# A change to a kernel

A Trainium2 kernel in raw Bass. Each change is traced through the code before it is run; then its result is given, and at the end why.

## The inputs

From the reference program:

~~~python
D_MODEL = 2048
BATCH = 1
SEQ = 256
DEPTH = 1
HEAD_DIM = 128
NSA_HEADS = 8
NSA_KV_HEADS = 2
CMP_LEN = 32
CMP_STRIDE = 16
CMP_HIDDEN = 2 * HEAD_DIM
SEL_BLOCK = 64
SEL_TOP_N = 16
NSA_WINDOW = 512
NSA_Q_CHUNK = 64
SWA_HEADS = 8
SWA_KV_HEADS = 2
SWA_WINDOW = 128
MOBA_HEADS = 8
MOBA_KV_HEADS = 2
MOBA_BLOCK = 256
MOBA_TOP_K = 3
MOBA_Q_CHUNK = 16
BAND_BLOCK = 128
N_BUCKETS = 32
BUCKET_MAX_DIST = 128
TOTAL_HEADS = NSA_HEADS + SWA_HEADS + MOBA_HEADS
N_BRANCHES = 3
MIX_WIDTH = NSA_HEADS * HEAD_DIM
D_FF = 4 * D_MODEL
RMS_EPS = 1e-6
NEG_INF = -1e30
FORCE_SCORE = 1e30
TINY = 1e-30
SPLIT_POINTS = tuple(int(v) for v in np.cumsum(SPLIT_SIZES)[:-1])
D_IN = sum(SPLIT_SIZES)
MEM_LEN = 256
EPS = 1e-6
POOL_WINDOWS = (2, 4, 8, 16)
POOL_GROUP_DIM = D_MODEL // 8
POOL_DIM = POOL_GROUP_DIM * len(POOL_WINDOWS)
HGRN_DK = 128
HGRN_DV = 128
HGRN_HEADS = D_MODEL // 256
HGRN_DIM = HGRN_HEADS * HGRN_DK
MIX_DIM = POOL_DIM + HGRN_DIM
IN_DIM = POOL_DIM + 4 * HGRN_DIM
def setup_inputs(seed=0):
    out = dict(first_inputs(seed))
    for name, value in second_inputs(seed + 1).items():
        if name != "x":
            out[name + "_2"] = value
    return out
def setup_inputs(seed=0):
    import zlib
    import numpy as np
    out = dict(_drawn_inputs(seed))
    spreads = {}
    factors = {'cmp_pos': 2.849,
     'swa_sinks': 8.0,
     'norm_mix': 7.232,
     'pool_scale_2': 3.863,
     'hgrn_norm_2': 8.0,
     'norm_xattn_2': 6.613,
     'norm_mem_2': 4.675,
     'norm_final_2': 7.973,
     'norm_mlp': 3.277,
     'norm_ffn_2': 8.0}
    for name, (base, spread) in spreads.items():
        noise = np.random.default_rng([zlib.crc32(name.encode()), seed]).standard_normal(out[name].shape)
        drawn = base * np.exp(spread * noise) if base else spread * noise
        out[name] = jnp.asarray(drawn.astype(out[name].dtype))
    for name, factor in factors.items():
        out[name] = (out[name] * factor).astype(out[name].dtype)
    return out
~~~

## The kernel

This version passes the check below. Parts that the changes do not touch are left out, as marked.

~~~python
from contextlib import ExitStack, contextmanager
import itertools
import math
import numpy as np
import concourse.bass as bass
from concourse import mybir
from concourse.alu_op_type import AluOpType as ALU
F32 = mybir.dt.float32
F32R = mybir.dt.float32r
U32 = mybir.dt.uint32
I32 = mybir.dt.int32
ACT = mybir.ActivationFunctionType
AX = mybir.AxisListType
ENG = mybir.EngineType
P = 128
D = 2048
S = 256
NH = S // P
# ... lines 19 to 30 left out
HALF = P // 2
# ... lines 32 to 42 left out
    def now(self):
        if Count.loop and Count.loop[1].get(self.name):
            it, per = Count.loop
            return it * per[self.name] + (self.n + self.used)
        return self.n + self.used
    def inc(self, instruction, by=1):
        instruction.then_inc(self.h, by)
        if Count.loop:
            assert self.name in Count.loop[1], self.name
            self.used += by
        else:
            self.n += by
        return self.now()
# ... lines 56 to 65 left out
def build(nc, a, out):
    ctx = ExitStack()
    with ctx:
        def sb(name, shape, dt=F32):
# ... lines 70 to 74 left out
        counts = []
        pe, act, dve, pool, sp = nc.tensor, nc.scalar, nc.vector, nc.gpsimd, nc.sync
# ... lines 77 to 79 left out
        X = sb("X", [P, NH, D])
        Y = sb("Y", [P, NH * D])
        IDENT = sb("IDENT", [P, P])
# ... lines 83 to 86 left out
        SMALL = sb("SMALL", [P, 512])
        FULL = sb("FULL", [P, 1], I32)
# ... lines 89 to 96 left out
        PS = ctx.enter_context(nc.psum_tensor("PS", [P, 8, 512], F32))
# ... lines 98 to 113 left out
        ld = [count(f"ld{i}") for i in range(6)]
# ... lines 115 to 118 left out
        s_act = count("s_act")
        s_dve = count("s_dve")
        s_pool = count("s_pool")
        s_pe = count("s_pe")
# ... lines 123 to 138 left out
        def A(i):
            return s_act.inc(i)
        def V(i):
            return s_dve.inc(i)
        def T(i):
            return s_pe.inc(i)
        OWN_SLOTS = 2 * RAW_SLOTS
        def stream_load(plan, beside):
            b = 0
            for passes, tiles in plan:
                def body(it, base, n=2 * len(tiles)):
                    for k, (w, index) in enumerate(tiles):
# ... lines 151 to 154 left out
                        if first - RAW_SLOTS in plain:
                            sp.wait_ge(pe_done, first - RAW_SLOTS + 2 + HL_SLOTS)
                        else:
                            sp.wait_ge(lo_done, it * n + (RAW_SLOTS + splits(first - RAW_SLOTS + 2)))
                        src = w[bass.ds(index(it), 1)].rearrange("t p n -> p (t n)")
                        sp.dma_start(RAW[:, slot:slot + 2, :].rearrange("p s n -> p (s n)"), src).then_inc(raw_in[slot // 2], 16)
# ... lines 161 to 168 left out
        def stream_experts(plan, ring):
            b = experts
            for passes, tiles in plan:
                n = 2 * len(tiles)
                assert n % WIDE_SLOTS == 0
                for it in range(passes):
                    for k, (w, index) in enumerate(tiles):
                        slot = (b - experts) % WIDE_SLOTS
                        if b - experts < RAW_SLOTS:
                            sp.wait_ge(lo_done, splits(b) + 2)
                        elif b - experts == RAW_SLOTS:
                            sp.wait_ge(pe_done, experts + HL_SLOTS)
                        elif b - experts == OWN_SLOTS:
                            sp.wait_ge(s_pe.h, state["routed"])
                        elif b - experts >= WIDE_SLOTS:
                            sp.wait_ge(lo_done, splits(b) + 2 + RAW_SLOTS - WIDE_SLOTS)
                        src = w[index(it)]
                        sp.dma_start(ring(slot, 2), src).then_inc(wide_in[slot // 2], 16)
# ... lines 187 to 196 left out
        at = {"b": 0, "stage": 0, "split_to": experts}
        ring = {"now": {"raw": lambda k: RAW[:, k, :], "in": raw_in, "slots": RAW_SLOTS, "from": 0, "hi": HI, "lo": LO, "pieces": HL_SLOTS, "lead": LEAD}}
        def split(b, it=0, per=0):
# ... lines 200 to 205 left out
            act.activation(r["hi"][:, hl, :], r["raw"](k), ACT.Copy).then_inc(hi_done, 1)
            dve.wait_ge(hi_done, it * per + (splits(b) + 1))
            dve.tensor_tensor(r["lo"][:, hl, :], r["raw"](k), r["hi"][:, hl, :].bitcast(F32), ALU.subtract).then_inc(lo_done, 1)
        class Stage:
# ... lines 210 to 217 left out
            def gemm(self, blocks, kt0, pair, cols=W512, m=P, lhs=None, hooks={}, ready=None, part=None, x=(XH, XL)):
# ... lines 219 to 222 left out
                for j in range(blocks):
# ... lines 224 to 226 left out
                    if ready is not None:
                        pe.wait_ge(s_lo.h, ready[j])
# ... lines 229 to 250 left out
        bank_free = [1, 1, 1, 1]
        def transpose_split(src, nk, kt0, gain=None, banks=(4, 5, 6, 7), j0=0, x=(XH, XL)):
            for j in range(j0, nk, 2):
                i = banks[(j // 2) % len(banks)]
                if bank_free[i - 4] is not None:
                    pe.wait_ge(s_lo.h, bank_free[i - 4])
# ... lines 257 to 281 left out
        def first_unit(gain, kt0=0, then={}, scaled=None):
            ready, marks = {}, {}
# ... lines 284 to 310 left out
        def rsqrt(out_, v, width):
            t = V(dve.reciprocal(out_, v))
            act.wait_ge(s_dve.h, t)
            t = A(act.activation(out_, out_, ACT.Sqrt))
            dve.wait_ge(s_act.h, t)
            sq = SMALL[:, 480:480 + width]
# ... lines 317 to 320 left out
            dve.tensor_scalar(sq, sq, -0.5, 1.5, ALU.mult, ALU.add)
# ... lines 322 to 324 left out
        R1ST, R2ND = SMALL[:, 468:470], SMALL[:, 470:472]
        def square_sums(src, ready=None):
            ss = SMALL[:, 464:466]
            t = V(dve.drain())
            act.wait_ge(s_dve.h, t)
            if ready:
                for e in (act, dve):
                    e.wait_ge(*ready)
            t = A(act.activation(Y3[:, 0, :], src[:, 0, :], ACT.Square, accum_out=ss[:, 0:1]))
            dve.tensor_tensor_reduce(Y3[:, 1, :], src[:, 1, :], src[:, 1, :], 1.0, 0.0, ALU.mult, ALU.add, ss[:, 1:2])
            dve.drain()
            dve.wait_ge(s_act.h, t)
# ... lines 337 to 350 stand in the diff
                ins = act.activation(o, X[:, h, cols], ACT.Square, accum_out=SUMS[:, 0, h, c:c + 1])
            A(ins)
        def factors_of_x(twice=False, for_act=True):
            n = 4 if twice else 2
            ss, v = SMALL[:, 464:464 + n], SMALL[:, 472:472 + n]
            dve.wait_ge(s_act.h, s_act.now())
            dve.tensor_reduce(ss, SMALL[:, 448:448 + 4 * n].rearrange("p (w c) -> p w c", c=4), AX.X, ALU.add)
            dve.drain()
            dve.tensor_scalar(v[:, 0:2], ss[:, 0:2], 1.0 / D, EPS, ALU.mult, ALU.add)
            dve.drain()
            if twice:
# ... lines 362 to 365 left out
                dve.tensor_scalar(v[:, 2:4], v[:, 2:4], 1.0 / D, EPS, ALU.mult, ALU.add)
                dve.drain()
            rsqrt(SMALL[:, 468:468 + n], v, n)
            if twice:
                dve.tensor_tensor(R2ND, R2ND, R1ST, ALU.mult)
            t = V(dve.drain())
            if for_act:
                act.wait_ge(s_dve.h, t)
        def pe_after_both():
            pe.wait_ge(s_dve.h, s_dve.now())
            pe.wait_ge(s_act.h, s_act.now())
        STAGE = work("stage", 0, 2048, 2)
        def store(pair, ready, slot, dst, func=ACT.Copy, r=None):
            act.wait_ge(pe_done, ready)
# ... lines 380 to 385 left out
        def add_to_x(pair, ready, cols):
            dve.wait_ge(pe_done, ready)
# ... lines 388 to 407 left out
        def fence():
            marks = [A(act.drain()), V(dve.drain()), T(pe.drain())]
            for e in (act, dve, pe):
                for s, t in zip((s_act, s_dve, s_pe), marks):
                    e.wait_ge(s.h, t)
# ... lines 413 to 418 left out
        def input_rows(c):
            t = slice(c * 512, (c + 1) * 512)
            sp.dma_start(X[:, :, t], a["x"][0].rearrange("(h p) n -> p h n", p=P)[:, :, t]).then_inc(x_in[c], 16)
        stream_load(plan[:-2], input_rows)
        for e in (act, dve, pe):
            e.wait_ge(ld[2].h, ld[2].now())
# ... lines 425 to 429 left out
        def bias_table():
            pe.wait_ge(sw[0].h, sw[0].now())
            t = T(pe.matmul(PS[0:24, 3, :], REL, OH, start=True, stop=True))
            dve.wait_ge(s_pe.h, t)
# ... lines 434 to 452 left out
        def gate_weights():
            act.wait_ge(sw[2].h, sw[2].now())
            t = A(act.activation(SWH[:, :], SW, ACT.Copy))
            dve.wait_ge(s_act.h, t)
# ... lines 457 to 475 left out
        dve.wait_ge(ld[0].h, ld[0].now())
# ... lines 477 to 489 left out
        SEL = Y[:, 4040:4072]
# ... lines 491 to 502 left out
        def compress_in(w):
            pe.wait_ge(ld[1].h, ld_c)
# ... lines 505 to 508 left out
            dve.wait_ge(s_pe.h, t)
            dve.tensor_copy(KTC, PS[:, 6 + w, :])
            dve.drain()
            dve.wait_ge(ld[4].h, ld[4].now())
# ... lines 513 to 524 left out
            xc_done[w] = V(dve.drain())
# ... lines 526 to 551 left out
        def compress_products(s, w, part):
            bank = 2 + 2 * w
# ... lines 554 to 575 left out
        def compress_T(w):
# ... lines 577 to 579 left out
            act.wait_ge(s_pe.h, T(mm))
            A(act.activation(HCT[:, :, 0:NC2], PS[:, 7, 0:64].rearrange("p (k c) -> p k c", k=2)[:, :, 0:NC2],
                             ACT.Gelu_apprx_tanh))
        def compress_out(w):
            pe.wait_ge(s_act.h, s_act.now())
            pe.wait_ge(s_dve.h, s_dve.now())
            if w == 0:
# ... lines 587 to 589 left out
                dve.wait_ge(s_pe.h, t)
                V(dve.tensor_copy(KC[:, :, 0:N_CMP], PS[:, 6, 0:NC2].rearrange("p (g c) -> p g c", g=2)))
            else:
# ... lines 593 to 597 left out
                dve.wait_ge(s_pe.h, t)
# ... lines 599 to 607 left out
        def cmp_bias():
# ... lines 609 to 615 left out
            V(dve.drain())
        def cmp_load(g):
            act.wait_ge(s_pe.h, s_pe.now())
            ld[1].inc(act.dma_start(AQ, cols_of(PROJ, 512 * g)), 16)
        def cmp_q(g):
            pe.wait_ge(ld[1].h, ld[1].now())
            pe.wait_ge(s_act.h, s_act.now())
# ... lines 623 to 627 left out
            act.wait_ge(s_pe.h, t)
            A(act.activation(CQT[:, 4 * g:4 * g + 4, :].rearrange("p i n -> p (i n)"),
                             PS[:, 4:6, :].rearrange("p a n -> p (a n)"), ACT.Copy))
        def cmp_logits():
            pe.wait_ge(s_act.h, s_act.now())
# ... lines 633 to 639 left out
            dve.wait_ge(s_pe.h, t)
# ... lines 641 to 647 left out
        def cmp_softmax():
            act.wait_ge(s_dve.h, s_dve.now())
            t = A(act.activation(CL, CL, ACT.Exp))
            dve.wait_ge(s_act.h, t)
# ... lines 652 to 708 left out
        def attend(n):
# ... lines 710 to 716 left out
            def transposes():
                if nsa:
                    pe.wait_ge(a_nsa.h, 128)
                    pe.wait_ge(s_act.h, state["ready"][0])
                    pe.wait_ge(s_dve.h, state["ready"][1])
# ... lines 722 to 735 left out
            def logits():
# ... lines 737 to 886 left out
        for it in range(2):
            s = Stage()
            for cc in range(2):
# ... lines 890 to 894 left out
                for m in range(3):
# ... lines 896 to 900 left out
                    dve.wait_ge(ld[2].h, gl)
# ... lines 902 to 910 left out
                    merged[c] = s_dve.h, V(dve.drain())
# ... lines 912 to 945 left out
        def hidden_T(t):
            pe.wait_ge(s_act.h, t)
# ... lines 948 to 952 left out
        FG = work("fg", 8192, 2048)
# ... lines 954 to 969 left out
        dve.wait_ge(ld[0].h, ld[0].now())
        s = Stage()
        gained, y_ready = {}, {}
        squares = work("squares", 0, 2048).rearrange("p (w h n) -> p w h n", w=2, h=2)
# ... lines 974 to 996 left out
        def mem_T(j):
            if j == 0:
                pe.wait_ge(ld[1].h, ld[1].now())
# ... lines 1000 to 1042 left out
        def pool_mean(c):
# ... lines 1044 to 1050 left out
            pe.wait_ge(s_act.h, s_act.now())
            for h in range(NH):
                mm = pe.matmul(PS[:, 4 + c % 2, 0:S], PU[:, h, c * P:(c + 1) * P], BAND[:, c // 2, h, :], start=h == 0, stop=h == 1)
            act.wait_ge(s_pe.h, T(mm))
            A(act.activation(PP[:, c, :], PS[:, 4 + c % 2, 0:S], ACT.Copy))
        def pool_mix(c):
            pe.wait_ge(s_act.h, s_act.now())
# ... lines 1058 to 1063 left out
            dve.wait_ge(m_mixH.h, m_mixH.inc(act.activation(XH[:, 16 + c, :], PS[:, 6 + c % 2, 0:S], ACT.Copy, scale=PSC[:, c:c + 1])))
# ... lines 1065 to 1069 left out
        def first_load():
            act.wait_ge(s_pe.h, pool_read)
# ... lines 1072 to 1096 left out
        V(dve.drain())
        levels = [32, 16, 8, 4, 2, 1, 0, 64, 128]
        q_gates = ld[1].now()
        for g in range(2):
            q_ps, f_ps = (PS[:, b:b + 2, :].rearrange("p a n -> p (a n)") for b in (4, 6))
            def loads():
                act.wait_ge(s_pe.h, s_pe.now())
# ... lines 1104 to 1106 left out
            def transposes():
                pe.wait_ge(ld[1].h, q_gates if g == 0 else ld[1].now())
# ... lines 1109 to 1116 left out
                act.wait_ge(s_pe.h, T(mm))
# ... lines 1118 to 1120 left out
            def forget():
                dve.wait_ge(s_act.h, s_act.now())
# ... lines 1123 to 1130 left out
            def log_sum():
                act.wait_ge(s_dve.h, s_dve.now())
                dve.wait_ge(s_act.h, A(act.activation(EE[0], AA, ACT.Ln)))
# ... lines 1134 to 1139 left out
                V(dve.drain())
            def blocks_of(H, *v):
                return [x.rearrange("p (b n) -> p b n", n=2 * H) for x in v]
            def exponents(n):
# ... lines 1144 to 1154 left out
                dve.wait_ge(s_pe.h, s_pe.now())
                dve.tensor_tensor(ev_[:, :, H:2 * H], av[:, :, H:2 * H], ref, ALU.subtract)
                act.wait_ge(s_dve.h, V(dve.tensor_tensor(ev_[:, :, 0:H], ref, av[:, :, 0:H], ALU.subtract)))
                A(act.activation(e, e, ACT.Exp))
            exp_done = {}
            def factors(n):
# ... lines 1161 to 1164 left out
                dve.wait_ge(s_act.h, exp_done[n])
# ... lines 1166 to 1185 left out
            def masked(n):
                H = levels[n]
                b = 4 if n % 2 == 0 else 6
                dve.wait_ge(s_pe.h, exp_done[n, "p"])
# ... lines 1190 to 1198 left out
            def out_products():
                pe.wait_ge(s_dve.h, s_dve.now())
                pe.wait_ge(ld[1].h, ld[1].now())
# ... lines 1202 to 1208 left out
            def out_squares():
                act.wait_ge(s_pe.h, s_pe.now())
                A(act.activation(EE[1], PS[:, 4:6, :].rearrange("p a n -> p (a n)"), ACT.Square))
                act.wait_ge(ld[2].h, ld[2].now())
                A(act.activation(EE[0], qff, ACT.Sigmoid))
            def out_norm():
                dve.wait_ge(s_act.h, s_act.now())
                dve.wait_ge(ld[2].h, ld[2].now())
# ... lines 1217 to 1220 left out
            def out_gate():
# ... lines 1222 to 1227 left out
                V(dve.drain())
# ... lines 1229 to 1288 left out
        def cross(u):
            def query(pair, ready):
                act.wait_ge(pe_done, ready)
# ... lines 1292 to 1349 left out
            def result():
                pe.wait_ge(m_head.h, u + 1)
                bank_free[:] = [s_lo.now()] * 4
# ... lines 1353 to 1361 left out
                add_to_x(c % 2, s.gemm(2, 16 + 4 * u, c % 2, hooks=hk), slice(c * 512, (c + 1) * 512))
                if after:
                    after(c)
            s.end()
# ... lines 1366 to 1371 stand in the diff
            ld[0].inc(act.dma_start(TRI, a["tri"]), 16)
            ld[0].inc(act.dma_start(IOTA, a["iota"][0].partition_broadcast(P)), 16)
            dve.wait_ge(s_tp.h, s_tp.now())
            dve.memset(ONES, 1.0)
# ... lines 1376 to 1378 left out
        m_tlo = Count(ctx, nc, "m_tlo", 0)
        x_final, x_T, pe_read = {}, {}, {}
        def router_weights():
            dve.wait_ge(sw[2].h, sw[2].now())
            w = SW[:, 0:DK * 20].rearrange("p (k n) -> p k n", n=20)
            t = V(dve.tensor_tensor(w, w, GAIN[:, 5, :].unsqueeze(2).to_broadcast([P, DK, 20]), ALU.mult))
# ... lines 1385 to 1390 stand in the diff
            x_T[c] = transpose_split(X, 4 * c + 4, 16, banks=(4, 5), j0=4 * c)
        def router_part(c):
            if c == 0:
                pe.wait_ge(m_router.h, 1)
# ... lines 1395 to 1403 left out
        def token_hi(c):
            t = slice(c * 512, (c + 1) * 512)
            act.wait_ge(*x_final[c])
            m_thi.inc(act.activation(HTOK[0][:, :, t], X[:, :, t], ACT.Copy))
        def token_lo(c):
            t = slice(c * 512, (c + 1) * 512)
            dve.wait_ge(m_thi.h, c + 1)
            m_tlo.inc(dve.tensor_tensor(HTOK[1][:, :, t], X[:, :, t], HTOK[0][:, :, t].bitcast(F32), ALU.subtract))
        def routed_T(c):
# ... lines 1413 to 1415 left out
            column_sums(c, squares=SQUARES)
# ... lines 1417 to 1419 left out
        def finish_chunk(c):
            x_final[c] = ev[c % 2].h, ev[c % 2].now()
        result = None
        for u in range(heads):
# ... lines 1424 to 1429 left out
            extra = dict(hooks={**hooks, **({0: result} if result else {})})
# ... lines 1431 to 1434 left out
        bank_free[:] = [s_lo.now()] * 4
        queries_read = at["b"] - 24 + HL_SLOTS
        act.wait_ge(pe_done, queries_read)
        parts = {}
        for c in range(3):
# ... lines 1440 to 1457 stand in the diff
            act.wait_ge(x.h, x.now())
        all_stored()
        work_memory.close()
        upper_memory.close()
        WIDE = sb("WIDE", [P, WIDE_SLOTS, BLK])
        def ring_at(slot, n=1):
            first = (slot + RAW_SLOTS) % WIDE_SLOTS
            return WIDE[:, first:first + n, :].rearrange("p s n -> p (s n)")
# ... lines 1466 to 1517 stand in the diff
            t = A(act.activation(WB, WB, ACT.Exp))
            dve.wait_ge(s_act.h, t)
            dve.tensor_reduce(PG, E4, AX.X, ALU.add)
            dve.tensor_scalar(T1, WB, 1.0, None, ALU.add)
            dve.drain()
            dve.reciprocal(PG, PG)
            dve.reciprocal(T1, T1)
# ... lines 1525 to 1554 stand in the diff
        GT = ROUNDED[:, 0:512].rearrange("p (x n) -> p x n", x=2)
        G2 = ROUNDED[:, 512:1024].rearrange("p (h n) -> p h n", h=2)
        YH, YL = (ROUNDED[:, c:c + 1024].rearrange("p (b n) -> p b n", b=2) for c in (1024, 2048))
        SIG, HID, HIDT = (Y[:, c:c + 512] for c in (0, 512, 1024))
        G1 = Y[:, 1536:1792].rearrange("p (h n) -> p h n", h=2)
        CW = SMALL[:, 288:290]
        m_rs = Count(ctx, nc, "m_rs", 0)
        m_rsC = Count(ctx, nc, "m_rsC", 0)
        m_pick = Count(ctx, nc, "m_pick", 0)
        m_gath = Count(ctx, nc, "m_gath", 0)
        m_slots = Count(ctx, nc, "m_slots", 0)
# ... lines 1566 to 1575 left out
        m_add = Count(ctx, nc, "m_add", 0)
        def pick(g):
            if g:
                dve.wait_ge(m_gath.h, m_gath.now())
            for h in range(NH):
# ... lines 1581 to 1587 stand in the diff
            if u == 1:
                pe.wait_ge(m_rowsC.h, m_rowsC.now())
                pe.wait_ge(m_rsC.h, g + 1)
            if u >= 2:
                pe.wait_ge(m_slots.h, 4 * g + u - 1)
# ... lines 1593 to 1598 stand in the diff
                    for h in range(NH):
# ... lines 1600 to 1619 stand in the diff
            for x in range(2):
                for h in range(NH):
                    ins = dve.tensor_scalar(G1[:, h, x * HALF:(x + 1) * HALF], IOTA[:, 0:HALF],
                                            SLOT[:, h, 2 * p + x:2 * p + x + 1], None, ALU.is_equal)
            m_rows.inc(ins)
        def rows_T(p):
            pe.wait_ge(m_rows.h, m_rows.now())
            pe.wait_ge(m_slots.h, m_slots.now())
# ... lines 1628 to 1631 left out
            for h in range(NH):
                pe.transpose(PS[:, 7, h * P:(h + 1) * P], G1[:, h, :], IDENT[:, :])
            for h in range(NH):
                mm = pe.matmul(PS[:, 7, 256:258], G1[:, h, :], COMB[:, h, 2 * p:2 * p + 2], start=h == 0, stop=h == 1)
# ... lines 1636 to 1639 left out
            act.activation(GT[:, p % 2, :], PS[:, 7, 0:256], ACT.Copy)
            act.activation(CW[0:HALF, p % 2:p % 2 + 1], PS[0:HALF, 7, 256:257], ACT.Copy)
            m_rowsC.inc(act.activation(CW[HALF:P, p % 2:p % 2 + 1], PS[HALF:P, 7, 257:258], ACT.Copy))
# ... lines 1643 to 1648 left out
        def two_products(b, bank, lhs, first, last):
            w = [tile_pair(b, 0), tile_pair(b, 1)]
            for q in range(4):
                for x in range(2):
                    mm = pe.matmul(PS[x * HALF:(x + 1) * HALF, bank, :], lhs(q, x), w[x][:, q, :],
# ... lines 1654 to 1658 left out
        def expert_pair(p):
            g, base = p // 2, experts + 48 * p
            def slots(t):
                return lambda q, x: XS[:, 4 * t + q, (2 * (p % 2) + x) * HALF:(2 * (p % 2) + x + 1) * HALF]
            rows(p)
            if p % 2 and g < 3:
                pick(g + 1)
            if p:
                pe.wait_ge(m_hid.h, m_hid.now())
            for m in range(2):
# ... lines 1669 to 1675 stand in the diff
                    two_products(base + 16 * m + 4 * t, m, slots(t), t == 0, t == 3)
                    if p and m == 0 and t == 0:
                        scatter(4 * p - 1)
                    if m == 0 and t == 3:
                        if p == 0:
# ... lines 1681 to 1696 left out
            pe.wait_ge(m_slots.h, m_slots.now())
            for k in range(4):
                mm = pe.transpose(PS[:, 6, k * P:(k + 1) * P], HID[:, k * P:(k + 1) * P], IDENT[:, :])
# ... lines 1700 to 1702 left out
            for c in range(4):
# ... lines 1704 to 1711 left out
                dve.wait_ge(m_yh.h, m_yh.inc(act.activation(yh, ps, ACT.Copy, scale=cw)))
# ... lines 1713 to 1718 left out
        def last_columns(c):
            column_sums(c)
            if c == 0:
                dve.wait_ge(ld[3].h, ld[3].now())
            else:
                t = slice((c - 1) * 512, c * 512)
                dve.wait_ge(s_act.h, squared[c - 1])
                dve.tensor_tensor(X[:, :, t], X[:, :, t], FG[:, t].unsqueeze(1).to_broadcast([P, 2, 512]), ALU.mult)
            squared[c] = s_act.now()
        squared = {}
        def scatter(n, after=None):
# ... lines 1730 to 1732 left out
            if n == 0:
                pe.wait_ge(m_slots.h, 4)
# ... lines 1735 to 1737 left out
                for part, y in enumerate((YH, YL)):
                    mm = pe.matmul(PS[:, 4 + h, :], GT[:, p % 2, h * P:(h + 1) * P], y[:, c % 2, :], start=part == 0, stop=part == 1)
            dve.wait_ge(m_out.h, m_out.inc(mm))
            x = X[:, :, c * 512:(c + 1) * 512]
            m_add.inc(dve.tensor_tensor(x, PS[:, 4:6, :], x, ALU.add))
# ... lines 1743 to 1749 stand in the diff
            factors_of_x()
            for c in (0, 3, 1, 2):
                t = slice(c * 512, (c + 1) * 512)
                for h in range(NH):
                    o, r = X[:, h, t], R1ST[:, h:h + 1]
                    if c < 2:
                        ins = act.activation(o, o, ACT.Copy, scale=r)
                    elif c == 2:
                        ins = dve.tensor_scalar(o, o, r, None, ALU.mult)
                    else:
                        ins = dve.scalar_tensor_tensor(out=o, in0=o, scalar=r, in1=FG[:, t], op0=ALU.mult, op1=ALU.mult)
                if c < 2:
                    sp.wait_ge(s_act.h, A(ins))
                else:
                    sp.wait_ge(s_dve.h, V(ins))
                st[0].inc(sp.dma_start(out[0, :, t].rearrange("(h p) n -> p h n", p=P), X[:, :, t]), 16)
        pair_memory.close()
        with ExitStack() as dense_memory:
            HB = Y[:, 0:1024].rearrange("p (h n) -> p h n", h=2)
            SG = Y[:, 1024:2048]
            HIDDEN = tuple(dense_memory.enter_context(nc.sbuf_tensor(n, [P, 8, S], F32R)) for n in ("HIDDEN_H", "HIDDEN_L"))
            HI2, LO2 = (dense_memory.enter_context(nc.sbuf_tensor(n, [P, 2, BLK], F32R)) for n in ("HI2", "LO2"))
            def expert_hidden(e, gate, up):
# ... lines 1773 to 1775 left out
                dve.wait_ge(s_act.h, t)
# ... lines 1777 to 1785 left out
                return V(dve.drain())
            def expert_T(t, kt0):
                pe.wait_ge(s_dve.h, t)
                bank_free[0] = bank_free[1] = s_lo.now()
# ... lines 1790 to 1802 left out
                    add_to_x(c % 2, s.gemm(4, 0, c % 2, x=HIDDEN), slice(c * 512, (c + 1) * 512))
            with nc.Else():
                for c in counts:
                    c.n = at_branch[0][c.name]
# ... lines 1807 to 1816 stand in the diff
                    hooks[j]()
                pe.wait_ge(s_lo.h, ready[7])
                weights()
                with loop(N_EXP // 2 - 1, {"ev0": 3, "ev1": 3, "ev2": 1, "ev3": 1, "s_act": 2, "s_dve": 2, "s_tp": 4, "s_hi": 4, "s_lo": 4}) as it:
# ... lines 1821 to 1826 left out
                fence()
                for c in range(4):
                    column_sums(c)
                fence()
                factors_of_x()
                dve.wait_ge(ld[3].h, ld[3].now())
                for q in range(4):
                    c = slice(q * 512, (q + 1) * 512)
                    for h in range(NH):
                        ins = dve.scalar_tensor_tensor(out=X[:, h, c], in0=X[:, h, c], scalar=R1ST[:, h:h + 1], in1=FG[:, c],
                                                       op0=ALU.mult, op1=ALU.mult)
                    act.wait_ge(s_dve.h, V(ins))
                    st[0].inc(act.dma_start(out[0, :, c].rearrange("(h p) n -> p h n", p=P), X[:, :, c]), 16)
# ... lines 1840 to 1842 left out
def make_plan(a):
# ... lines 1844 to 1875 left out
    for passes, first in ((N_EXP // 2 - 1, 0), (1, N_EXP // 2 - 1)):
        pair = []
        for w, j, x in itertools.product(("w_gate_2", "w_up_2", "w_down_2"), range(4), range(2)):
            pair.append((a[w], lambda it, j=j, x=x, first=first: (it + first) * 8 + (4 * x + j)))
        plan.append((passes, pair))
    return plan
def constants():
    dist = np.arange(512) - 256
    n = np.maximum(dist, 0)
    ratio = np.log(np.maximum(n, 1).astype(np.float32) / np.float32(16)) / np.float32(math.log(128 / 16))
    large = np.minimum(16 + (ratio * 16).astype(np.int32), 31)
    bucket = np.where(n < 16, n, large)
    onehot = np.zeros((34, 512), np.float32)
    onehot[bucket, np.arange(512)] = 1.0
    onehot[:32, dist < 0] = 0.0
    onehot[32] = dist < 0
    onehot[33] = dist >= 128
    onehot = np.ascontiguousarray(onehot[:, ::-1])
    maskrows = np.zeros((2, 24), np.float32)
    maskrows[0] = NEG
    maskrows[1, 8:16] = NEG
    t, s = np.arange(S)[None, :], np.arange(S)[:, None]
    band = np.stack([((t - s >= 0) & (t - s < w)) / np.minimum(t + 1, w) - (t == s) for w in (2, 4, 8, 16)]).astype(np.float32)
    q, k = np.arange(P)[None, :], np.arange(P)[:, None]
    levels = [(q // (2 * h) == k // (2 * h)) & (k % (2 * h) < h) & (q % (2 * h) >= h) for h in (64, 32, 16, 8, 4, 2, 1)]
# ... lines 1901 to 1907 stand in the diff
def tiled(w, rows=W512, cols=W512):
    w = np.asarray(w)
    w = w.reshape(-1, w.shape[-2] // rows, rows // P, P, w.shape[-1] // cols, cols)
    return w.transpose(0, 4, 1, 3, 2, 5).reshape(-1, P, rows // P * cols)
# ... lines 1912 to 1915 left out
LAYOUT["cmp_pos"] = lambda v: np.asarray(v)[0].transpose(0, 2, 1)
def kernel(**inputs):
# ... lines 1918 to 1921 left out
    inputs["xattn_wkv"] = np.concatenate([np.asarray(inputs.pop(n))[0] for n in ("xattn_wk_2", "xattn_wv_2")], axis=1)
    w_in = np.asarray(inputs["w_in"])[0]
    inputs["w_in_gates"] = w_in[:, 2560:2584]
    inputs["w_in"] = np.concatenate([w_in[:, :2560], w_in[:, 2584:]], axis=1)
    inputs["gains"] = np.concatenate([by_feature(inputs.pop(g)) for g in (
        "norm_mix", "norm_mlp", "norm_mix_2", "norm_xattn_2", "norm_mem_2", "norm_ffn_2")], axis=1)
    for name, value in {**inputs, **constants()}.items():
        v = np.ascontiguousarray(LAYOUT.get(name, np.asarray)(value))
# ... lines 1930 to 1935 left out
~~~

## The check

Each version is built for the chip and then run in the instruction-level simulator with its race detector on. The run must end, and the outputs must be finite and agree with the reference within bounds. A version can fail by a data race, a semaphore race, a deadlock, NaN or inf, wrong values, a read of memory that it has not written, or a refusal by the build. The simulator fills memory that was never written with NaN and refuses most reads of bytes that still belong to an earlier tile.

## Change 1, to the kernel above

~~~diff
--- before.py
+++ after.py
@@ -337,14 +337,18 @@
             rstd(ss, R1ST, SMALL[:, 466:468], D, 2)
             act.wait_ge(s_dve.h, V(dve.drain()))
         SUMS = SMALL[:, 448:464].rearrange("p (w h c) -> p w h c", w=2, h=2)
-        def column_sums(c, squares=None):
+        def column_sums(c, squares=None, ready=None):
             cols = slice(c * 512, (c + 1) * 512)
-            t = V(dve.drain())
+            if ready is None:
+                t = V(dve.drain())
             if c == 0:
                 act.activation(SMALL[:, 500:501], IDENT[:, 0:1], ACT.Sqrt)
             if c == 0 and squares is None:
                 act.wait_ge(s_lo.h, s_lo.now())
-            act.wait_ge(s_dve.h, t)
+            if ready is None:
+                act.wait_ge(s_dve.h, t)
+            else:
+                act.wait_ge(*ready)
             act.drain()
             for h in range(NH):
                 o = PS[:, 6 + h, :] if squares is None else squares[:, h, :]
@@ -1366,6 +1370,7 @@
         TRI, ONES, IOTA = (Y[:, c:c + P] for c in (2304, 2432, 2560))
         SQUARES = Y[:, 0:1024].rearrange("p (h n) -> p h n", h=2)
         RANK = SMALL[:, 40:44]
+        RESET = Y[:, 2688:2720]
         def routing_tables():
             act.wait_ge(s_tp.h, s_tp.now())
             ld[0].inc(act.dma_start(RANK, a["rank"][0].partition_broadcast(P)), 16)
@@ -1385,6 +1390,8 @@
             act.wait_ge(s_dve.h, t)
             t = A(act.activation(SWH[:, 0:DK * 20], SW[:, 0:DK * 20], ACT.Copy))
             dve.wait_ge(s_act.h, t)
+            dve.wait_ge(ld[0].h, ld[0].now())
+            dve.tensor_scalar(RESET.rearrange("p (g n) -> p g n", n=4), RANK.unsqueeze(1).to_broadcast([P, 8, 4]), 3.5, None, ALU.is_lt)
             m_router.inc(dve.tensor_tensor(SWL[:, 0:DK * 20], SW[:, 0:DK * 20], SWH[:, 0:DK * 20].bitcast(F32), ALU.subtract))
         def rows_T_of_x(c):
             pe.wait_ge(*x_final[c])
@@ -1440,18 +1447,24 @@
             parts[2 * c + 2] = lambda c=c: routed_T(c)
             parts[2 * c + 3] = lambda c=c: chunk_router(c)
         add_head(3, parts, finish_chunk)
+        def keep_on(n):
+            for _ in range(n):
+                pe.matmul(PS[:, 0, 0:P], IDENT[:, :], IDENT[:, :], start=True, stop=True)
         rows_T_of_x(3)
-        token_lo(2)
-        column_sums(3, squares=SQUARES)
+        column_sums(3, squares=SQUARES, ready=x_final[3])
         factors_of_x(for_act=False)
+        keep_on(6)
         mm = router_part(3)
         state["routed"] = T(mm)
         act.wait_ge(s_pe.h, state["routed"])
         LOGT = SMALL[0:20, 192:448]
-        pe.wait_ge(s_act.h, A(act.activation(LOGT, PS[0:20, 7, 0:S], ACT.Copy)))
+        logits_out = A(act.activation(LOGT, PS[0:20, 7, 0:S], ACT.Copy))
+        keep_on(3)
+        pe.wait_ge(s_act.h, logits_out)
         for h in range(NH):
             mm = pe.transpose(PS[:, 7, h * 20:(h + 1) * 20], LOGT[:, h * P:(h + 1) * P], IDENT[0:20, 0:20])
         logits_T = T(mm)
+        keep_on(14)
         token_hi(3)
         bank_free[:] = [s_lo.now()] * 4
         for x in (s_act, s_dve, s_pe):
@@ -1466,52 +1479,64 @@
         FG = sb("FINAL", [P, 2048])[:, :]
         stream_experts(plan[-2:], ring_at)
         COMB = GATE[:, :, 0:16]
-        LGT = SMALL[:, 0:40].rearrange("p (h n) -> p h n", h=2)
-        OHG = SMALL[:, 56:64].rearrange("p (h n) -> p h n", h=2)
-        E4 = SMALL[:, 64:72].rearrange("p (h n) -> p h n", h=2)
+        GROUPS, E4, OHG, CG = (SMALL[:, c:c + 8].rearrange("p (h n) -> p h n", h=2) for c in (0, 64, 56, 24))
+        BEST1, BEST2 = SMALL[:, 8:16], SMALL[:, 16:24]
         T1, T2, PG, WB, TG, R1 = (SMALL[:, 72 + 2 * i:74 + 2 * i] for i in range(6))
-        SEL, O1, O2, CHOSEN = (SMALL[:, c:c + 32].rearrange("p (h n) -> p h n", h=2) for c in (192, 224, 256, 128))
+        SEL, SEL2, O1, O2, COUNT, OG1, OG2, CHOSEN = (SMALL[:, c:c + 32] for c in (192, 224, 256, 292, 324, 356, 388, 128))
         SLOT = SMALL[:, 160:192].rearrange("p (h n) -> p h n", h=2)
         dve.wait_ge(ld[0].h, ld[0].now())
         pe.wait_ge(ld[0].h, ld[0].now())
         dve.wait_ge(s_pe.h, logits_T)
-        dve.tensor_tensor(LGT, PS[:, 7, 0:40].rearrange("p (h n) -> p h n", h=2), R1ST.unsqueeze(2).to_broadcast([P, 2, 20]), ALU.mult)
+        logits = PS[:, 7, 0:40].rearrange("p (h n) -> p h n", h=2)
+        def by_half(v):
+            return v.rearrange("p (h n) -> p h n", h=2)
+        def by_group(v):
+            return v.rearrange("p (g n) -> p g n", n=4)
+        def wide(v, n):
+            return v.unsqueeze(2).to_broadcast([P, v.shape[1], n])
+        groups = OHG.rearrange("p h n -> p (h n)")
+        group_counts = CG.rearrange("p h n -> p (h n)")
+        dve.tensor_tensor(by_half(SEL), logits[:, :, 4:20], wide(R1ST, 16), ALU.mult)
+        dve.tensor_tensor(GROUPS, logits[:, :, 0:4], wide(R1ST, 4), ALU.mult)
         dve.drain()
-        def wide(v, n):
-            return v.unsqueeze(2).to_broadcast([P, 2, n])
-        def first_max(x, top, onehot, n):
-            rank = RANK.unsqueeze(1).to_broadcast([P, n // 2, 4])
-            by4 = onehot.rearrange("p h (j k) -> p (h j) k", k=4)
-            dve.tensor_reduce(top, x, AX.X, ALU.max)
-            dve.drain()
-            dve.tensor_tensor(onehot, x, wide(top, n), ALU.is_equal)
-            dve.drain()
-            dve.tensor_tensor(by4, by4, rank, ALU.mult)
-            dve.drain()
-            dve.tensor_reduce(R1, onehot, AX.X, ALU.max)
-            dve.drain()
-            dve.tensor_tensor(onehot, onehot, wide(R1, n), ALU.is_equal)
-            dve.drain()
-        grp = LGT[:, :, 0:4]
-        first_max(grp, TG, OHG, 4)
-        dve.tensor_scalar(E4, OHG, 1e38, -1e38, ALU.mult, ALU.add)
+        dve.tensor_reduce(BEST1, by_group(SEL), AX.X, ALU.max)
+        dve.tensor_reduce(TG, GROUPS, AX.X, ALU.max)
         dve.drain()
-        for h in range(NH):
-            dve.tensor_tensor(SEL[:, h, :].rearrange("p (j k) -> p j k", k=4), LGT[:, h, 4:20].rearrange("p (j k) -> p j k", k=4),
-                              E4[:, h, :].unsqueeze(2).to_broadcast([P, 4, 4]), ALU.add)
+        dve.tensor_tensor(by_group(O1), by_group(SEL), wide(BEST1, 4), ALU.is_equal)
+        dve.tensor_tensor(OHG, GROUPS, wide(TG, 4), ALU.is_equal)
         dve.drain()
-        first_max(SEL, T1, O1, 16)
-        dve.scalar_tensor_tensor(out=SEL, in0=O1, scalar=-3e38, in1=SEL, op0=ALU.mult, op1=ALU.add)
+        dve.tensor_tensor_scan(COUNT, RESET, O1, 0.0, ALU.mult, ALU.add)
+        dve.tensor_tensor_scan(group_counts, RESET[:, 0:8], groups, 0.0, ALU.mult, ALU.add)
         dve.drain()
-        first_max(SEL, T2, O2, 16)
-        chosen = V(dve.tensor_tensor(CHOSEN, O1, O2, ALU.add))
-        token_lo(3)
+        dve.scalar_tensor_tensor(out=O1, in0=COUNT, scalar=1.0, in1=O1, op0=ALU.is_equal, op1=ALU.mult)
+        dve.scalar_tensor_tensor(out=groups, in0=group_counts, scalar=1.0, in1=groups, op0=ALU.is_equal, op1=ALU.mult)
+        dve.drain()
+        dve.scalar_tensor_tensor(out=SEL2, in0=O1, scalar=-3e38, in1=SEL, op0=ALU.mult, op1=ALU.add)
+        dve.tensor_tensor(by_group(OG1), by_group(O1), wide(groups, 4), ALU.mult)
+        dve.drain()
+        dve.tensor_reduce(BEST2, by_group(SEL2), AX.X, ALU.max)
+        dve.drain()
+        dve.tensor_tensor(by_group(O2), by_group(SEL2), wide(BEST2, 4), ALU.is_equal)
+        dve.drain()
+        dve.tensor_tensor_scan(COUNT, RESET, O2, 0.0, ALU.mult, ALU.add)
+        dve.tensor_tensor(by_group(OG2), by_group(O2), wide(groups, 4), ALU.mult)
+        dve.drain()
+        dve.scalar_tensor_tensor(out=OG2, in0=COUNT, scalar=1.0, in1=OG2, op0=ALU.is_equal, op1=ALU.mult)
+        dve.drain()
+        chosen = V(dve.tensor_tensor(CHOSEN, OG1, OG2, ALU.add))
         RB, RR = Y[:, 1792:2048], Y[:, 2048:2304].rearrange("p (h n) -> p h n", h=2)
         for h in range(NH):
-            dve.tensor_scalar(RR[:, h, :], ONES, R1ST[:, h:h + 1], None, ALU.mult)
+            ins = dve.tensor_scalar(RR[:, h, :], ONES, R1ST[:, h:h + 1], None, ALU.mult)
+        factors_spread = V(ins)
         def weights():
             dve.drain()
-            dve.tensor_tensor(E4, grp, wide(TG, 4), ALU.subtract)
+            dve.tensor_tensor(BEST1, BEST1, groups, ALU.mult)
+            dve.tensor_tensor(BEST2, BEST2, groups, ALU.mult)
+            dve.drain()
+            dve.tensor_reduce(T1, by_half(BEST1), AX.X, ALU.add)
+            dve.tensor_reduce(T2, by_half(BEST2), AX.X, ALU.add)
+            dve.drain()
+            dve.tensor_tensor(E4, GROUPS, wide(TG, 4), ALU.subtract)
             t = V(dve.tensor_tensor(WB, T2, T1, ALU.subtract))
             act.wait_ge(s_dve.h, t)
             A(act.activation(E4, E4, ACT.Exp))
@@ -1525,30 +1550,22 @@
             dve.drain()
             dve.tensor_tensor(T2, WB, T1, ALU.mult)
             dve.drain()
-            dve.tensor_tensor(O1, O1, wide(T1, 16), ALU.mult)
-            dve.tensor_tensor(O2, O2, wide(T2, 16), ALU.mult)
-            dve.drain()
-            dve.tensor_tensor(O1, O1, O2, ALU.add)
-            dve.drain()
-            dve.tensor_tensor(COMB, O1, wide(PG, 16), ALU.mult)
+            dve.tensor_tensor(by_half(OG1), by_half(OG1), wide(T1, 16), ALU.mult)
+            dve.tensor_tensor(by_half(OG2), by_half(OG2), wide(T2, 16), ALU.mult)
+            dve.drain()
+            dve.tensor_tensor(OG1, OG1, OG2, ALU.add)
+            dve.drain()
+            dve.tensor_tensor(COMB, by_half(OG1), wide(PG, 16), ALU.mult)
             V(dve.drain())
         pe.wait_ge(s_dve.h, chosen)
-        pe.matmul(PS[:, 6, 0:32], TRI, CHOSEN.rearrange("p h n -> p (h n)"), start=True, stop=False)
-        pe.matmul(PS[:, 6, 16:32], ONES, CHOSEN[:, 0, :], start=False, stop=True)
-        pe.matmul(PS[:, 6, 32:48], ONES, CHOSEN[:, 0, :], start=True, stop=False)
-        t = T(pe.matmul(PS[:, 6, 32:48], ONES, CHOSEN[:, 1, :], start=False, stop=True))
-        dve.wait_ge(s_pe.h, t)
-        dve.tensor_tensor(SLOT, PS[:, 6, 0:32].rearrange("p (h n) -> p h n", h=2), CHOSEN, ALU.mult)
-        dve.tensor_reduce(R1[:, 0:1], PS[:, 6, 32:48], AX.X, ALU.max)
+        pe.matmul(PS[:, 6, 0:32], TRI, CHOSEN, start=True, stop=False)
+        numbered = T(pe.matmul(PS[:, 6, 16:32], ONES, CHOSEN[:, 0:16], start=False, stop=True))
+        pe.matmul(PS[:, 6, 32:48], ONES, CHOSEN[:, 0:16], start=True, stop=False)
+        counted = T(pe.matmul(PS[:, 6, 32:48], ONES, CHOSEN[:, 16:32], start=False, stop=True))
+        keep_on(5)
+        dve.wait_ge(s_pe.h, numbered)
+        dve.tensor_tensor(SLOT, PS[:, 6, 0:32].rearrange("p (h n) -> p h n", h=2), by_half(CHOSEN), ALU.mult)
         dve.drain()
-        dve.tensor_scalar(SLOT, SLOT, -1.0, None, ALU.add)
-        dve.tensor_scalar(FULL[:, :], R1[:, 0:1], HALF + 0.5, None, ALU.is_gt)
-        fence()
-        for e in (pool, sp):
-            e.wait_ge(s_dve.h, s_dve.now())
-        ld[3].inc(act.dma_start(FG, a["norm_final_2"].partition_broadcast(P)), 16)
-        full = nc.values_load(FULL[0:1, 0:1], min_val=0, max_val=1)
-        at_branch = {c.name: c.n for c in counts}, dict(at), list(bank_free)
         pair_memory = ExitStack()
         XS = pair_memory.enter_context(nc.sbuf_tensor("XS", [P, DK, 256], F32))
         ROUNDED = pair_memory.enter_context(nc.sbuf_tensor("ROUNDED", [P, 3072], F32R))
@@ -1581,7 +1598,7 @@
                 ins = dve.tensor_tensor(G2[:, h, :].rearrange("p (x n) -> p x n", x=4), IOTA[:, 0:HALF].unsqueeze(1).to_broadcast([P, 4, HALF]),
                                         SLOT[:, h, 4 * g:4 * g + 4].unsqueeze(2).to_broadcast([P, 4, HALF]), ALU.is_equal)
             m_pick.inc(ins)
-        def gather(g, u):
+        def gather_products(g, u):
             bank = 6 if u % 2 else (0 if g else 4)
             if u == 0:
                 pe.wait_ge(m_pick.h, g + 1)
@@ -1593,6 +1610,7 @@
             if g == 0:
                 pe.wait_ge(m_thi.h, u + 1)
                 pe.wait_ge(m_tlo.h, u + 1)
+            marks = []
             for k in range(4):
                 kt = 4 * u + k
                 for part in range(2):
@@ -1600,20 +1618,51 @@
                         mm = pe.matmul(PS[:, bank + k // 2, (k % 2) * 256:(k % 2) * 256 + 256],
                                        HTOK[part][:, h, kt * P:(kt + 1) * P], G2[:, h, :],
                                        start=part + h == 0, stop=part + h == 2)
-            gathered = m_gath.inc(mm)
-            if u == 0:
-                for h in range(NH):
-                    mm = pe.matmul(PS[:, 6, 0:256], RR[:, h, :], G2[:, h, :].bitcast(F32), start=h == 0, stop=h == 1)
-                act.wait_ge(m_rs.h, m_rs.inc(mm))
-                if g:
-                    act.wait_ge(m_slots.h, 4 * g)
-                m_rsC.inc(act.activation(RB, PS[:, 6, 0:256], ACT.Copy))
-                dve.wait_ge(m_rsC.h, g + 1)
-            dve.wait_ge(m_gath.h, gathered)
+                if k % 2:
+                    marks.append(m_gath.inc(mm))
+            return bank, marks
+        def norms_gathered(g):
+            pe.wait_ge(m_pick.h, g + 1)
+            pe.wait_ge(s_dve.h, factors_spread)
+            if g:
+                pe.wait_ge(m_slots.h, 4 * g)
+            for h in range(NH):
+                mm = pe.matmul(PS[:, 6, 0:256], RR[:, h, :], G2[:, h, :].bitcast(F32), start=h == 0, stop=h == 1)
+            m_rs.inc(mm)
+        def norms_out(g):
+            act.wait_ge(m_rs.h, g + 1)
+            if g:
+                act.wait_ge(m_slots.h, 4 * g)
+            m_rsC.inc(act.activation(RB, PS[:, 6, 0:256], ACT.Copy))
+            dve.wait_ge(m_rsC.h, g + 1)
+        def slots_out(g, u, bank, marks):
             for k in range(4):
+                if k % 2 == 0:
+                    dve.wait_ge(m_gath.h, marks[k // 2])
                 ins = dve.scalar_tensor_tensor(out=XS[:, 4 * u + k, :], in0=PS[:, bank + k // 2, (k % 2) * 256:(k % 2) * 256 + 256],
                                                scalar=GAIN[:, 5, 4 * u + k:4 * u + k + 1], in1=RB, op0=ALU.mult, op1=ALU.mult)
             m_slots.inc(ins)
+        def gather(g, u):
+            if u == 0:
+                norms_gathered(g)
+                norms_out(g)
+            slots_out(g, u, *gather_products(g, u))
+        pick(0)
+        dve.wait_ge(s_pe.h, counted)
+        dve.tensor_reduce(R1[:, 0:1], PS[:, 6, 32:48], AX.X, ALU.max)
+        dve.drain()
+        dve.tensor_scalar(FULL[:, :], R1[:, 0:1], HALF + 0.5, None, ALU.is_gt)
+        full_known = V(dve.drain())
+        token_lo(3)
+        norms_gathered(0)
+        gathered = gather_products(0, 0)
+        act.wait_ge(s_dve.h, full_known)
+        pe.wait_ge(s_dve.h, full_known)
+        for e in (pool, sp):
+            e.wait_ge(s_dve.h, full_known)
+        ld[3].inc(act.dma_start(FG, a["norm_final_2"].partition_broadcast(P)), 16)
+        full = nc.values_load(FULL[0:1, 0:1], min_val=0, max_val=1)
+        at_branch = {c.name: c.n for c in counts}, dict(at), list(bank_free)
         def rows(p):
             if p:
                 dve.wait_ge(m_rowsT.h, m_rowsT.now())
@@ -1669,7 +1718,8 @@
                 for t in range(4):
                     if p == 0 and m == 0:
                         if t == 0:
-                            gather(0, 0)
+                            norms_out(0)
+                            slots_out(0, 0, *gathered)
                         if t < 3:
                             gather(0, t + 1)
                     pe.wait_ge(m_slots.h, 4 * g + (max(t, 2) if p and m == 0 else t) + 1)
@@ -1743,7 +1793,6 @@
             if after:
                 after(c)
         with nc.If(full == 0):
-            pick(0)
             for p in range(N_EXP // 2):
                 expert_pair(p)
             scatter(2 * N_EXP - 1, last_columns)
@@ -1807,10 +1856,9 @@
                 bank_free[:] = at_branch[2]
                 at["split_to"] = total
                 ring["now"] = {"raw": ring_at, "in": wide_in, "slots": WIDE_SLOTS, "from": experts, "hi": HI2, "lo": LO2, "pieces": 2, "lead": 1}
+                fence()
                 for b in range(1):
                     split(experts + b)
-                for e in (act, dve):
-                    e.wait_ge(m_tlo.h, m_tlo.now())
                 lead, hooks, ready = first_unit(GAIN[:, 5, :], 0, scaled=(X, R1ST))
                 lead()
                 for j in range(4):
@@ -1901,7 +1949,7 @@
     levels = np.stack(levels + [q == k]).astype(np.float32)
     return {"ident": np.eye(P, dtype=np.float32), "onehot": onehot, "maskrows": maskrows, "band": band,
             "levels": levels, "rank": np.array([[4, 3, 2, 1]], np.float32),
-            "tri": (k <= q).astype(np.float32), "iota": np.arange(P, dtype=np.float32)[None]}
+            "tri": (k <= q).astype(np.float32), "iota": np.arange(1, P + 1, dtype=np.float32)[None]}
 def by_feature(v):
     v = np.asarray(v)
     return v.reshape(-1, P).T
~~~

### Trace

1. Diff, hunk by hunk.
- `column_sums` gains `ready`, which replaces the DVE-drain wait.
- `RESET = Y[:, 2688:2720]` is new, and `router_weights` writes it from `RANK` after a wait on `ld[0]`.
- The tail of the router drops `token_lo(2)`. It gains `keep_on` matmuls into PS bank 0 columns 0:128 and a `logits_out` mark.
- The routing is rewritten over SMALL with scans. `SLOT` loses its `-1.0`, the old fence before the branch goes, and the `numbered` and `counted` marks are new.
- `gather` is split into `norms_gathered`, `norms_out`, `gather_products` and `slots_out`. `pick(0)`, `norms_gathered(0)` and `gather_products(0, 0)` move ahead of the branch, and the `FULL` computation moves behind `pick(0)`.
- `expert_pair` finishes the pre-issued gather, and the `If` body loses `pick(0)`.
- The Else branch gains `fence()` and loses its `m_tlo` wait.
- `iota` becomes 1..128.

2. `column_sums(3, squares=SQUARES, ready=x_final[3])`. Is X chunk 3 final before ACT squares it? `finish_chunk` sets `x_final[c]` to the `ev` mark after the add, and `act.wait_ge(*ready)` waits for it. SQUARES is written by ACT itself, behind `act.drain()`. The Sqrt warm-up writes only SMALL[500], and runs only for c == 0. Ordered.

3. RESET. `RANK` is [4,3,2,1], so `is_lt` 3.5 gives [0,1,1,1], eight times over 32 columns. The DVE waits on `ld[0].now()` first. Whether `routing_tables` is traced before `router_weights` rests on left-out lines. TRI, ONES and IOTA end at 2688, so RESET meets none of them.

4. SMALL layout: GROUPS 0:8, BEST1 8:16, BEST2 16:24, CG 24:32, RANK 40:44, OHG 56:64, E4 64:72, T1 to R1 72:84, CHOSEN 128:160, SLOT 160:192, SEL 192:224, SEL2 224:256, O1 256:288, CW 288:290, O2 292:324, COUNT 324:356, OG1 356:388, OG2 388:420. These are disjoint. LOGT covers 192:448 on 20 partitions, and PE reads it last in the transposes marked `logits_T`. The DVE waits on that mark before writing SEL. No overlap is live.

5. Values. For a group with hits [0,1,1,0], the scan gives [0,1,2,2]. `COUNT == 1` times O1 leaves only the first hit. RESET zero at columns 0, 4, 8 and so on stops carry between groups; `RESET[:, 0:8]` does this for the two halves of four groups. SEL2 drops the winner by -3e38, and BEST2 is the next maximum. Multiplying by `groups` keeps two experts of the best group. In `weights`, T1 sums BEST1 times a one-hot, which is the chosen maximum. A drain or a semaphore wait stands between each DVE write and its dependent read. The arithmetic agrees with the old form.

6. The slot base. TRI is inclusive, so chosen rows number from 1 and unchosen rows hold 0. `iota` now starts at 1, so `is_equal` picks the same column as before, and 0 matches none. Consistent in both `pick` and `rows`.

7. `keep_on` into bank 0. Could an add still read bank 0? `rows_T_of_x(3)` makes PE wait for `x_final[3]`, and the chunk 2 add precedes that on the DVE queue. Later keepers follow on PE in order. Nothing printed reads bank 0 meanwhile.

8. `numbered`. PE issues TRI into PS[6, 0:32], then ONES into 16:32 with the mark `numbered`, then two more matmuls into PS[6, 32:48] ending in `counted`. The DVE runs `dve.wait_ge(s_pe.h, numbered)` and reads PS[6, 0:32] for SLOT. Does anything hold matmuls three and four back until that read ends? No PE wait stands between them. PE writes bank 6, all quadrants, while the DVE reads bank 6. The Trainium skill, on its PSUM page, says two engines on one bank and quadrant collide even at disjoint columns. The old code waited for the last of the four. This is an unordered bank conflict.

9. The early gather in bank 6. DVE order after SLOT: `dve.drain()`, `pick(0)` ending in `m_pick.inc(ins)` (m_pick = 1), `dve.wait_ge(s_pe.h, counted)`, then `dve.tensor_reduce(R1[:, 0:1], PS[:, 6, 32:48], ...)`. PE order: `counted`, `keep_on(5)`, then `norms_gathered(0)` with `pe.wait_ge(m_pick.h, 1)` and `pe.wait_ge(s_dve.h, factors_spread)`, then matmuls into `PS[:, 6, 0:256]`.
`factors_spread` is the RR write, before `pick(0)`. With g = 0, the m_slots wait is skipped. So PE may start once pick's last instruction completes, while the reduce after it still reads columns 32:48. The reduce's successor mark, `full_known`, is waited by PE only after `norms_gathered(0)` and `gather_products(0, 0)`. The bytes 32:48 are read by the DVE and overwritten by PE with no order between them. If PE wins, R1 also holds a wrong count, and FULL may be wrong. This one overlaps in bytes, not only in bank.

10. Later accesses. `norms_out(0)` waits m_rs = 1. `gather_products(0, 0)` uses banks 4 and 5, and its marks fall after k = 1 and k = 3, one per bank; `slots_out` waits each before its bank. `gather(0, 1)` goes to banks 6 and 7; PE waits there `m_rsC >= 1`, which covers the RB read.

11. `token_lo(2)` was removed. The printed explicit calls now include only `token_lo(3)`. `gather_products(0, 3)` waits `m_tlo >= 4`. Whether the left-out lines of the chunk router call it for chunk 2 cannot be seen. If they do not, chunk 2 of HTOK[1] is unwritten, m_tlo stops at 3 and PE hangs, but only inside the branch, after steps 8 and 9.

12. Else branch. `fence()` now drains ACT, DVE and PE before the first split, which covers token_lo and the early gather products. That closes the removed m_tlo wait.

13. Weighing. The routing arithmetic and layout hold. The faults met first are in PSUM bank 6, before the branch: the SLOT read beside matmuls three and four, then the count read in 32:48 beside `norms_gathered(0)`. Both lack any ordering wait whatever the timing. The possible m_tlo hang comes later and rests on unseen lines. The forecast is a data race reported on PSUM bank 6.

Verdict before the run: it fails with a data race (chance of passing: 7 in 100).

### Result

The version failed with a data race.

~~~text
PsumBankConflict: PSUM bank conflict (core 0): DVE READ(PS) and the earlier PE WRITE(PS) both use PSUM bank 6, partitions 0-31, and nothing orders them: the earlier instruction is PE instruction #10366 and engine DVE is only synchronized with PE instructions through #10364.
Prior Instruction I-13796 :  PE Matmult out=[dt.float32@PS_set+3104:[[4096, 128], [1, 16]]] in=[dt.float32@SMALL_set+144:[[512, 128], [1, 16]], dt.float32@Y_set+2432:[[4096, 128], [1, 128]]] start_tensor_calc=False stop_tensor_calc=True tile_size=(128, 128) tile_position=(0, 0)  update:S[s_pe]++1
Current Instruction I-13803 : DVE TensorTensor wait:S[s_pe]>=44 out=[dt.float32@SMALL_set+160:[[512, 128], [1, 32]]] in=[dt.float32@PS_set+3072:[[4096, 128], [1, 32]], dt.float32@SMALL_set+128:[[512, 128], [1, 32]]] op=AluOpType.mult 
~~~

## Trying a fix

Step 8 found this. The DVE's s_pe>=44 is `numbered`, PE #10364; PE #10366 is `counted`, writing PS+3104, bank 6 column 32. Moving the counts to bank 7 also cures step 9. The remaining `token_lo` calls go by `m_tlo.now()`, for step 11's likely missing chunk 2.

~~~diff
--- before.py
+++ after.py
@@ -1561,6 +1561,6 @@
         pe.matmul(PS[:, 6, 0:32], TRI, CHOSEN, start=True, stop=False)
         numbered = T(pe.matmul(PS[:, 6, 16:32], ONES, CHOSEN[:, 0:16], start=False, stop=True))
-        pe.matmul(PS[:, 6, 32:48], ONES, CHOSEN[:, 0:16], start=True, stop=False)
-        counted = T(pe.matmul(PS[:, 6, 32:48], ONES, CHOSEN[:, 16:32], start=False, stop=True))
+        pe.matmul(PS[:, 7, 32:48], ONES, CHOSEN[:, 0:16], start=True, stop=False)
+        counted = T(pe.matmul(PS[:, 7, 32:48], ONES, CHOSEN[:, 16:32], start=False, stop=True))
         keep_on(5)
         dve.wait_ge(s_pe.h, numbered)
@@ -1650,9 +1650,10 @@
         pick(0)
         dve.wait_ge(s_pe.h, counted)
-        dve.tensor_reduce(R1[:, 0:1], PS[:, 6, 32:48], AX.X, ALU.max)
+        dve.tensor_reduce(R1[:, 0:1], PS[:, 7, 32:48], AX.X, ALU.max)
         dve.drain()
         dve.tensor_scalar(FULL[:, :], R1[:, 0:1], HALF + 0.5, None, ALU.is_gt)
         full_known = V(dve.drain())
-        token_lo(3)
+        for c in range(m_tlo.now(), 4):
+            token_lo(c)
         norms_gathered(0)
         gathered = gather_products(0, 0)
~~~

The logits in bank 7 are read before `chosen`, which PE awaits. The count read ends before `full_known`, which PE awaits before using bank 7 again, and `m_pick` orders the SLOT read before bank 6 is rewritten. The loop brings `m_tlo` to 4 without repeating a chunk. The remaining risk is the removed fence: early writes to ROUNDED and the final-gain load reuse memory whose earlier users are partly in left-out lines. Chance of passing: 77 in 100.

The patched version passed the check.

The run confirms that the patched version passes the check; it was not run on a chip. The patch cures the conflict with no added wait, and `SLOT` still goes by `numbered`. No run tested the `token_lo` loop alone. Its need is a guess at left-out lines: if those had already called chunk 2, `range(m_tlo.now(), 4)` would call only chunk 3. The early gather is kept, and the fence before the branch stays out.

## Why change 1 failed

The rule is on the PSUM page of the Trainium skill: a TensorE write and a VectorE read must not meet in one bank and quadrant, whatever their columns. Before the change the mark stood on the last of the four matmuls, and `pick(0)` came after the count's reduce.

A run on the chip could go wrong too, though none is shown: such a meeting raises `PSUM_COLLISION`, and the reads mostly return wrong data.

The trace in hindsight. The forecast was right, and step 8 decided it. Step 9's race stands in the printed code but was not reported; the patched version lacks it, since the reduce reads bank 7 and PE waits for `full_known` before it writes that bank again. Step 11 rested on left-out lines and remains likely but unproven: no run had the bank move without the `token_lo` loop. Step 3 also leaned on left-out lines for when `RANK` is loaded.

To carry over. When a wait is moved from the last matmul of a run to an earlier one, check every later matmul that nothing holds back until the released read has ended for the same PSUM bank as that read: on trn2 accesses to disjoint columns of one bank and quadrant can still collide.
